# A change to a kernel

A Trainium2 kernel in raw Bass. Each change is traced through the code before it is run; then its result is given, and at the end why.

## The inputs

From the reference program:

~~~python
D_MODEL = 1024
BATCH = 1
SEQ = 512
DEPTH = 1
CONV_W = D_MODEL // 2
N_HEADS = 8
HEAD_DIM = (D_MODEL - CONV_W) // N_HEADS
ATTN_W = N_HEADS * HEAD_DIM
IN_COLS = 3 * CONV_W + 3 * ATTN_W
CONV_K = 3
D_FF = 2816
PLE_DIM = 256
DILATED_PAIRS = ((128, 1), (512, 4), (2048, 16))
BLOCK = 128
EPS = 1e-6
MIX_WIDTH = D_MODEL
A_HEADS = 4
A_DV = MIX_WIDTH // 2 // A_HEADS
A_DK = A_DV // 2
B_HEADS = 4
B_DV = MIX_WIDTH // 2 // B_HEADS
B_DK = B_DV // 2
A_QK = A_HEADS * A_DK
A_V = A_HEADS * A_DV
B_QK = B_HEADS * B_DK
B_V = B_HEADS * B_DV
GLA_RANK = 16
GLA_GATE_TEMP = 16.0
CONV_W_2 = 3
CHUNK = 64
IN_WIDTHS = (2 * A_QK, A_V, A_V, 4 * A_HEADS, B_QK, B_QK, B_V, B_V, 2 * GLA_RANK)
IN_COLS_2 = 2 * A_QK + A_V + A_V + 4 * A_HEADS + B_QK + B_QK + B_V + B_V + 2 * GLA_RANK
_drawn_inputs = setup_inputs
def setup_inputs(seed=0):
    out = dict(first_inputs(seed))
    for name, value in second_inputs(seed + 1).items():
        if name != "x":
            out[name + "_2"] = value
    return out
def setup_inputs(seed=0):
    import zlib
    import numpy as np
    out = dict(_drawn_inputs(seed))
    spreads = {}
    factors = {'conv_b': 7.12,
     'ffn_conv_b': 8.0,
     'g_ple': 6.096,
     'mlstm_conv_b_2': 4.954,
     'mlstm_norm_2': 3.201,
     'gla_b_2': 34.865,
     'ffn_conv_b_2': 6.084,
     'gla_norm_2': 5.644}
    for name, (base, spread) in spreads.items():
        noise = np.random.default_rng([zlib.crc32(name.encode()), seed]).standard_normal(out[name].shape)
        drawn = base * np.exp(spread * noise) if base else spread * noise
        out[name] = __import__('jax').numpy.asarray(drawn.astype(out[name].dtype))
    for name, factor in factors.items():
        out[name] = (out[name] * factor).astype(out[name].dtype)
    return out
~~~

## The kernel

This version passes the check below. Parts that the changes do not touch are left out, as marked.

~~~python
from contextlib import ExitStack
import concourse.bass as bass
from concourse import mybir
F32 = mybir.dt.float32
F32R = mybir.dt.float32r
ALU = mybir.AluOpType
ACT = mybir.ActivationFunctionType
P = 128
T = 512
NT = T // P
D = 1024
DK = D // P
# ... lines 13 to 17 left out
HD = 64
H2 = 4
DV = 128
UW = 8 * P
NS = 6
# ... lines 23 to 37 left out
NPRM = _param_columns()
class Stage:
    def __init__(self, sem, base):
        self.sem = sem
        self.base = base
UNITS = {}
# ... lines 44 to 49 left out
        UNITS[name] = (at, n)
# ... lines 51 to 56 left out
def tokens(j, n=1):
    return slice(j * P, (j + n) * P)
def build(nc, dram, out):
    ctx = ExitStack()
    with ctx:
        base = [(nc.sbuf_base + 63) // 64 * 64]
        def put(name, shape, dt, at=None):
            size = 4
            for s in shape[1:]:
                size *= s
            if at is None:
                at = base[0]
                base[0] += (size + 31) // 32 * 32
            return nc.alloc_sbuf_tensor_at(name, shape, dt, offset=at)
        KB = 1024
        X = put("X", [P, DK, T], F32)
# ... lines 73 to 75 left out
        A_at = base[0]
# ... lines 77 to 79 left out
        RAW = put("RAW", [P, NS, UW], F32)
        WL = put("WL", [P, NS, UW], F32R, WL_at)
        WH = put("WH", [P, NS, UW], F32R)
        TMP_at = base[0]
        TMP = put("TMP", [P, 4, T], F32)
        PAD = put("PAD", [P, 2, T + 2], F32)
        ACC = put("ACC", [P, T], F32)
        SQ = put("SQ", [P, 2, T], F32)
        RS = put("RS", [P, T], F32)
# ... lines 89 to 94 stand in the diff
        YL = put("YL", [P, DK, T], F32R, S_at + 16 * KB)
        YC = put("YC", [P, CK, T], F32, S_at + 8 * KB)
        QT = put("QT", [P, CK, T], F32, S_at + 32 * KB)
        KT = put("KT", [P, CK, T], F32, S_at + 40 * KB)
        V = put("V", [P, NT, CW], F32, S_at + 48 * KB)
        BT = put("BT", [P, H1, T], F32, S_at + 56 * KB)
        YA = put("YA", [P, NT, CW], F32, S_at + 72 * KB)
        SC = put("SC", [P, 2, T], F32, S_at + 80 * KB)
        PT = put("PT", [P, 2, T], F32, S_at + 84 * KB)
# ... lines 104 to 111 left out
        GH = put("GH", [P, DK, T], F32R, S_at)
        GL = put("GL", [P, DK, T], F32R, S_at + 16 * KB)
        R = S_at + 32 * KB
        VB = put("VB", [P, NT, CW], F32, R)
        YB = put("YB", [P, H2, T], F32, R + 8 * KB)
        AO = put("AO", [P, NT, CW], F32, R + 16 * KB)
        KQT = put("KQT", [P, 2, 2, T], F32, R + 24 * KB)
        XG = put("XG", [P, 2, T], F32, R + 32 * KB)
        SAB = put("SAB", [P, 2, 2, T], F32, R + 32 * KB)
        LVB = put("LVB", [P, 2, 2, T], F32, R + 40 * KB)
        STB = put("STB", [P, 2, T], F32, R + 44 * KB)
        LM = put("LM", [P, 7 * HD], F32, R + 48 * KB)
        AK = put("AK", [P, 2, T], F32, R + 52 * KB)
# ... lines 125 to 135 stand in the diff
        PS = ctx.enter_context(nc.psum_tensor("PS", [P, 8, T], F32))
        pb = [PS[:, i, :] for i in range(8)]
        def sem(name):
            return ctx.enter_context(nc.semaphore(name))
        def prm(name, i=0, rows=slice(0, P)):
            return PRM[rows, PCOLS[name] + i:PCOLS[name] + i + 1]
# ... lines 142 to 146 left out
        def ge(eng, s, v, more=0):
            if isinstance(s, Stage):
                s, more = s.sem, more + s.base
            eng.wait_ge(s, v + more)
        def wait(eng, s, i, per, v):
            if per * i + v > 0:
                ge(eng, s, per * i + v)
# ... lines 154 to 165 stand in the diff
        s_hi = sem("s_hi")
        s_split = sem("s_split")
        s_used = sem("s_used")
        s_xin = [sem(f"s_xin{i}") for i in range(4)]
# ... lines 170 to 193 left out
        for w in ("pad", "t1", "ta", "t3", "act", "up", "h", "sh", "sl"):
            s_chunk = sem(f"s_ffn_{w}")
            FS["ffn"][w], FS["ffn2"][w] = Stage(s_chunk, 0), Stage(s_chunk, FC)
        s_pin, s_ph, s_pl, s_pgt, s_sg, s_pm, s_ppj, s_pp = (
# ... lines 198 to 203 stand in the diff
        s_ybr = sem("s_ybr")
        s_y2p = sem("s_y2p")
        STAB = (TMP[:, 2:4, :], STB)
# ... lines 207 to 211 left out
        (s_sel, s_row, s_rw8, s_gabs, s_stk, s_stt, s_cols, s_dup, s_msk, s_gpr, s_lax, s_la, s_xg, s_lm) = (
            sem(f"s_{w}") for w in ("sel", "row", "rw8", "gabs", "stk", "stt", "cols", "dup", "msk", "gpr", "lax",
                                      "la", "xg", "lm"))
        s_vb, s_aof, s_dd, s_ee, s_lv, s_gs, s_gb, s_sad, s_sao, s_go, s_oc, s_ybq = (
            sem(f"s_{w}") for w in ("vb", "aof", "dd", "ee", "lv", "gs", "gb", "sad", "sao", "go", "oc", "ybq"))
        s_apad, s_a1, s_a3, s_aqk, s_br, s_va, s_zero = (
            sem(f"s_{w}") for w in ("apad", "a1", "a3", "aqk", "br", "va", "zero"))
        s_bc, s_ms2, s_ad, s_w, s_sw, s_mo, s_hb, s_hf, s_hst, s_gn, s_y2t, s_y2h, s_y2l = (
# ... lines 220 to 229 left out
        def _(sp):
            def load_x(k):
                sp.dma_start(X[:, k:k + 2, :], dram["x"][:, k:k + 2, :]).then_inc(s_xin[k // 2], 16)
            load_x(0)
            sp.dma_start(PRM[:], dram["params"]).then_inc(s_prm, 16)
            for u in range(NU):
                slot, width = u % NS, width_of(u)
                if u >= NS:
                    sp.wait_ge(s_used, u - NS + 1)
                sp.dma_start(RAW[:, slot, 0:width], dram["w"][u, :, 0:width]).then_inc(s_raw[slot], 16)
                if u < 3:
                    load_x(2 * u + 2)
                if u == 0:
                    sp.dma_start(CST[:], dram["consts"]).then_inc(s_cst, 16)
                if u == 3:
                    sp.dma_start(BT[:], dram["bias"]).then_inc(s_bt, 16)
# ... lines 246 to 250 left out
        def _(pool):
            def split(u):
                slot, width = u % NS, width_of(u)
                if u >= NS:
                    pool.wait_ge(s_used, u - NS + 1)
                pool.wait_ge(s_raw[slot], 16 * (u // NS + 1))
                nc.gpsimd.tensor_scalar(WH[:, slot, 0:width], RAW[:, slot, 0:width], 1.0, 1.0, ALU.mult, ALU.mult
                                        ).then_inc(s_hi, 1)
                pool.wait_ge(s_hi, u + 1)
                nc.gpsimd.tensor_tensor(WL[:, slot, 0:width], RAW[:, slot, 0:width],
                                        WH[:, slot, 0:width].bitcast(F32), ALU.subtract).then_inc(s_split, 1)
# ... lines 262 to 299 stand in the diff
                                        ALU.subtract).then_inc(s_y2p, 1)
            split_range(UNITS["wo2"][0] + NS, UNITS["ffn2"][0] + NS)
            def over_rms(n, mix, done, tiles):
# ... lines 303 to 310 left out
        def _(pe):
# ... lines 312 to 315 left out
            def ready(u):
                pe.wait_ge(s_split, u + 1)
# ... lines 318 to 326 left out
            def col_unit(u, o, hi, lo, each=None):
                return col_tiles(u, range(DK), range(DK), o, hi, lo, each)
# ... lines 329 to 438 left out
            nc.tensor.matmul(pb[0], INVD, ACC[:], start=True, stop=True).then_inc(s_ycms, 1)
# ... lines 440 to 450 left out
            for m in range(WB, DK):
                ready(UNITS["wo"][0] + m)
                ge(pe, s_x["ffn"], m - WB + 1)
                col_unit(UNITS["wo"][0] + m, pb[m % WB], YH, YL).then_inc(s_used, 1)
            def ffn(f, norm, down, free):
                S, u0 = FS[f], UNITS[f][0]
                def chunk(c):
                    for w, s in enumerate((S["pad"], S["up"])):
# ... lines 459 to 461 left out
                        col_unit(u, pb[2 * (c % FB) + w], AH, AL).then_inc(s_used, 1)
# ... lines 463 to 499 left out
            for m in range(DK):
                u = UNITS["pgate"][0] + m
                ready(u)
# ... lines 503 to 506 left out
                col_unit(u, pb[m % 2], AH, AL, s_gl["ple"] if m == 0 else None).then_inc(s_used, 1)
            def key_query_units(pair, bank):
                for n in range(2):
# ... lines 510 to 519 stand in the diff
                u = UNITS["bva"][0] + n
                ready(u)
                row_unit(u, n, GH, GL, each=s_gl["mix2"]).then_inc(s_used, 1)
            u = UNITS["small"][0]
            ready(u)
            pe.wait_ge(s_pgt, DK)
            col_unit(u, pb[0], GH, GL, s_gl["mix2"]).then_inc(s_used, 1)
            statistic("mix2", True, bank=2)
            for n in range(2, 4):
                u = UNITS["bvb"][0] + n - 2
                ready(u)
                row_unit(u, n, GH, GL).then_inc(s_used, 1)
                if n == 2:
                    pe.wait_ge(s_row, 1)
# ... lines 534 to 563 stand in the diff
                    kq = level(3 + m) if m < 6 else KQT[:, p, :, :]
                    for u in range(2):
                        c = slice(j * P + u * HD, j * P + (u + 1) * HD)
# ... lines 567 to 571 left out
                if n:
                    pe.wait_ge(s_sao, n)
                for l, c in ((2, tokens(j)), (1, tokens(j ^ 1)), (0, slice(2 * P, T) if j < 2 else slice(0, 2 * P))):
                    kq = level(l)
                    for hh in range(2):
                        r = slice(hh * HD, (hh + 1) * HD)
                        ins = nc.tensor.matmul(PS[:, 2 + hh, c], kq[r, 0, tokens(j)], kq[r, 1, c],
                                               start=True, stop=True)
                ins.then_inc(s_gb, 1)
            def mix_step(n):
                p, j = divmod(n, NT)
# ... lines 583 to 591 stand in the diff
                        ins = nc.tensor.matmul(PS[:, 6 + hh, tokens(i)], SAB[:, n % 2, hh, tokens(i)],
# ... lines 593 to 621 stand in the diff
            def stabilisers(h):
                if h == 0:
                    pe.wait_ge(s_zero, 32)
# ... lines 625 to 631 left out
            def lstm_scores(n):
                h, j = divmod(n, NT)
                hp, ht = (h % 2) * HD, h // 2
                if n == 0:
                    pe.wait_ge(s_aqk, 4)
                    pe.wait_ge(s_sao, 2 * NT)
                if n >= 2:
                    pe.wait_ge(s_sw, 2 * (n - 1))
                nc.tensor.matmul(pb[2 + n % 2], AK[hp:hp + HD, ht, tokens(j)], AQ[hp:hp + HD, ht, :],
                                 start=True, stop=True).then_inc(s_ms2, 1)
# ... lines 642 to 648 stand in the diff
                    pe.wait_ge(s_sw, 2 * n + d + 1)
                    tiles = range(j, NT) if d == 0 else range(0, j + 1)
                    for i in tiles:
                        m = NT * d + i
                        first = j == (0 if d == 0 else i) and m % 3 == 0
                        ins = nc.tensor.matmul(state_bank(d, i), WT[:, n % 2, d, tokens(i)], VA[:, j, h, :],
                                               start=first, stop=(j == NT - 1), skip_group_check=True)
                ins.then_inc(s_mo, 1)
            def output_gate(n):
                m, third = divmod(n, 3)
                u = UNITS["br"][0] + m
                if third == 0:
                    ready(u)
# ... lines 662 to 668 stand in the diff
                    ins.then_inc(s_used, 1)
            def turn_output(n):
                if n < H2:
# ... lines 672 to 676 left out
                src = YB[:, n, :] if n < H2 else YM[:, n - H2, :]
# ... lines 678 to 720 left out
            for m in range(WB, DK):
                ready(u0 + m)
                pe.wait_ge(s_mix, m - WB + 1)
                col_unit(u0 + m, pb[m % WB], YH, YL).then_inc(s_used, 1)
# ... lines 725 to 729 left out
        def _(act):
            n_ac = [0]
            def link(ins):
                n_ac[0] += 1
                ins.then_inc(s_ac, 1)
                act.wait_ge(s_ac, n_ac[0])
            A = nc.scalar.activation
            def norm_tile(n, gain, i, per, j, hi, x=None, split=True):
                src = at(X, i, j, per) if x is None else x
# ... lines 739 to 756 left out
            def head_root(u):
                act.wait_ge(s_hms, u + 1)
                q = u < CK
                A(SC[:, u % 2, :], pb[2 + u % 2], ACT.Sqrt, bias=EPS64_C if q else EPS_C,
                  scale=1.0 if q else 1.0 / HD).then_inc(s_hsd, 1)
# ... lines 762 to 797 left out
            for n in range(steps + 1):
# ... lines 799 to 803 left out
                if n >= 1:
# ... lines 805 to 809 left out
                    A(PT[:, m % 2, 0:w], pb[4 + m % 2][:, 0:w], ACT.Copy).then_inc(s_ptc, 1)
# ... lines 811 to 820 left out
            A(TMP[:, 3, :], pb[0], ACT.Sqrt, bias=EPS_C, scale=float(D) / CW).then_inc(s_ycsd, 1)
            for j in range(CK):
                act.wait_ge(s_yn, j + 1)
                A(YH[:, j, :], SC[:, j % 2, :], ACT.Copy).then_inc(s_ynh, 1)
            act.wait_ge(s_yt, 1)
            act.wait_ge(s_yl, CK)
            for b in range(CK):
                A(YH[:, CK + b, :], pb[4 + b], ACT.Copy, scale=prm("g_oa", b)).then_inc(s_yh, 1)
# ... lines 829 to 832 left out
            def ffn(f, norm, func, down):
                S = FS[f]
                norm_root(norm)
                def chunk(i, j):
                    wait(act, S["pad"], i, 2, j + 1)
                    wait(act, S["h"], i, 2, j - 1)
                    A(TMP[:, j, :], PAD[:, j, 0:T], ACT.Identity, bias=prm_at("fcb" + sfx, 0, i, 2, j),
                      scale=prm_at("fcw" + sfx, 0, i, 2, j)).then_inc(S["t1"].sem, 1)
                    wait(act, S["t3"], i, 2, j + 1)
                    A(TMP[:, j, :], TMP[:, j, :], func).then_inc(S["act"].sem, 1)
                    wait(act, S["h"], i, 2, j + 1)
                    A(at(SH, i, j, 2), TMP[:, 2 + j, :], ACT.Copy).then_inc(S["sh"].sem, 1)
# ... lines 845 to 848 left out
                if f == "ffn":
                    ge(act, S["sl"], FC)
                    act.dma_start(PIN[:], dram["p"]).then_inc(s_pin, 16)
                    act.wait_ge(s_pin, 16)
                    for q in range(2):
                        A(PH[:, q, :], PIN[:, q, :], ACT.Copy).then_inc(s_ph, 1)
# ... lines 855 to 865 left out
            for m in range(DK):
# ... lines 867 to 870 left out
                A(PP[:, m, :], pb[PBANK[m % 4]], ACT.Copy).then_inc(s_pp, 1)
                if m == 3:
                    norm_root("ple")
                    act.dma_start(SAB[64:96, 1, 1, :], dram["gla_w"]).then_inc(s_sel, 16)
            for m in range(DK + 2):
                if m < DK:
                    act.wait_ge(s_pgt, m + 1)
                    A(SG[:, m, :], TMP[:, m % 2, :], ACT.Sigmoid).then_inc(s_sg, 1)
                if m >= 2:
# ... lines 880 to 885 stand in the diff
            link(A(ROW[1], SQ[32:40, 0, :], ACT.Identity, bias=prm("gfb", 0, slice(32, 40))))
            link(A(ROW[2], ROW[1], ACT.Abs))
            link(A(ROW[2], ROW[2], ACT.Exp, scale=-1.0))
# ... lines 889 to 921 stand in the diff
                d = DIST[p][l % 2].rearrange("p d (n s w) -> p d n s w", s=2, w=b)
                A(d[:, :, :, 0, :], d[:, :, :, 0, :], ACT.Exp, scale=-1.0 / 16.0)
                A(d[:, :, :, 1, :], d[:, :, :, 1, :], ACT.Exp, scale=1.0 / 16.0).then_inc(s_ee, 1)
            def conv_first_tap(m):
                dst = (AQ if m < 2 else AK)[:, m % 2, :]
                act.wait_ge(s_apad, m + 1)
                A(dst, PAD[:, 0, 0:T], ACT.Identity, bias=prm("mcb", m), scale=prm("mcw", m)).then_inc(s_a1, 1)
# ... lines 929 to 932 left out
            def heads_out(p):
                act.wait_ge(s_go, NT * (p + 1))
                act.wait_ge(s_lv, NL * (p + 1))
                A(YB[:, 2 * p:2 * p + 2, :], PS[:, 6:8, :], ACT.Copy).then_inc(s_oc, 1)
            def far_copied(n):
                act.wait_ge(s_gb, n + 1)
                if n >= 2:
                    act.wait_ge(s_go, n - 1)
# ... lines 941 to 960 stand in the diff
                for m in taps.get(l, ()):
# ... lines 962 to 980 stand in the diff
                    A(YH[:, H2 + m, :], BR[:, m, :], ACT.Copy).then_inc(s_y2h, 1)
            def high_turned(heads):
                for m in heads:
                    act.wait_ge(s_y2t, H2 + m + 1)
                    A(YH[:, m, :], pb[TBANK[H2 + m]], ACT.Copy, scale=prm("mnorm", m)).then_inc(s_y2h, 1)
            def stabilisers_copied(h):
                act.wait_ge(s_bc, h + 1)
                act.wait_ge(s_ybq, 1)
# ... lines 989 to 991 left out
                for d in range(2):
                    A(STAB[h % 2][:, d, :], pb[d], ACT.Copy).then_inc(s_bcc, 1)
# ... lines 994 to 1000 left out
            for n in range(NT * H2 + 1):
                if n < NT * H2:
# ... lines 1003 to 1005 left out
                    for d in range(2):
# ... lines 1007 to 1011 left out
                        A(WT[:, n % 2, d, tokens(j)], WT[:, n % 2, d, tokens(j)], ACT.Exp).then_inc(s_w, 1)
# ... lines 1013 to 1025 left out
                if n == 3 * H2 + 1:
# ... lines 1027 to 1029 left out
                    act.wait_ge(s_ybq, 2)
                    A(MSS[:, 0:3 * NT], MSS[:, 0:3 * NT], ACT.Sqrt, bias=EPS_C, scale=1.0 / DV).then_inc(s_gn, 1)
# ... lines 1032 to 1037 left out
            act.wait_ge(s_ybq, 3)
            A(MSS[:, 3 * NT:], MSS[:, 3 * NT:], ACT.Sqrt, bias=EPS_C, scale=1.0 / DV).then_inc(s_gn, 1)
            high_turned(range(3, 4))
            for m in range(DK):
                act.wait_ge(s_used, UNITS["wo2"][0] + m + 1)
                norm_tile("post", None, m // 2, 2, m % 2, None, x=pb[m % WB], split=False)
                A(MIX[:, m, :], pb[m % WB], ACT.Copy, scale=prm("post2", m)).then_inc(s_mix, 1)
# ... lines 1045 to 1049 left out
        def _(dve):
            V_ = nc.vector
            n_vc = [0]
            def link(ins):
                n_vc[0] += 1
                ins.then_inc(s_vc, 1)
                dve.wait_ge(s_vc, n_vc[0])
            def low(n, gain, i, per, j, hi, lo):
# ... lines 1058 to 1180 left out
            def ffn(f, norm, down):
# ... lines 1182 to 1184 left out
                def up(i, j):
                    wait(dve, s_used, i, 4, u0 + 2 * j + 2)
                    wait(dve, S["sl"], i, 2, j - 1)
                    V_.tensor_tensor(TMP[:, 2 + j, :], pb[2 * ((2 * i + j) % FB) + 1], RS[:], ALU.mult).then_inc(S["up"].sem, 1)
                def chunk(i, j):
# ... lines 1190 to 1197 left out
                    V_.scalar_tensor_tensor(t, PAD[:, j, 1:T + 1], prm_at("fcw" + sfx, FC, i, 2, j), t,
                                            ALU.mult, ALU.add).then_inc(S["ta"].sem, 1)
                    wait(dve, S["ta"], i, 2, j + 1)
                    V_.scalar_tensor_tensor(t, PAD[:, j, 2:T + 2], prm_at("fcw" + sfx, 2 * FC, i, 2, j), t,
                                            ALU.mult, ALU.add).then_inc(S["t3"].sem, 1)
# ... lines 1203 to 1209 left out
                    V_.tensor_tensor(at(SL, i, j, 2), TMP[:, 2 + j, :], at(SH, i, j, 2).bitcast(F32),
                                     ALU.subtract).then_inc(S["sl"].sem, 1)
# ... lines 1212 to 1236 left out
            for m in range(DK + 2):
                if m < DK:
# ... lines 1239 to 1241 left out
                    V_.tensor_tensor(TMP[:, m % 2, :], pb[m % 2], RS[:], ALU.mult).then_inc(s_pgt, 1)
                if 1 <= m <= DK:
# ... lines 1244 to 1247 left out
                    V_.tensor_tensor(X[:, n, :], X[:, n, :], SG[:, n, :], ALU.add).then_inc(s_x["mix2"].sem, 1)
                if m >= 2:
                    g4(m - 2)
            link(V_.memset(PAD[:, :, T + 1:T + 2], 0.0))
            norm_reciprocal("mix2", 2)
# ... lines 1253 to 1271 stand in the diff
                dve.wait_ge(s_used, UNITS[f"kq{pair}"][0] + 2)
# ... lines 1273 to 1289 stand in the diff
            dve.wait_ge(s_lm, 16)
            def distance(p, l):
                b = (BIG + SMALL)[l]
                if l == 0:
                    dve.wait_ge(s_xg, 2 * (p + 1))
                if l >= 2:
                    dve.wait_ge(s_lv, NL * p + l - 1)
                x = CUM[p].rearrange("p d (n w) -> p (d n) w", w=2 * b)
                ref = x[:, :, b - 1:b].to_broadcast([P, T // b, 2 * b])
                V_.tensor_tensor(DIST[p][l % 2].rearrange("p d (n w) -> p (d n) w", w=2 * b), x, ref,
                                 ALU.subtract).then_inc(s_dd, 1)
            def decayed(p, l):
# ... lines 1302 to 1304 left out
                if l == 0:
                    dve.wait_ge(s_dup, 2 * (p + 1))
# ... lines 1307 to 1316 left out
            def conv_tile(m):
                dve.wait_ge(s_used, UNITS["aqk"][0] + m + 1)
                if m:
                    dve.wait_ge(s_a3, m)
                V_.tensor_tensor(PAD[:, 0, 1:T + 1], pb[4 + m % 2], RS[:], ALU.mult).then_inc(s_apad, 1)
                dst = (AQ if m < 2 else AK)[:, m % 2, :]
                dve.wait_ge(s_apad, m + 1)
# ... lines 1324 to 1326 left out
                V_.scalar_tensor_tensor(dst, PAD[:, 0, 2:T + 2], prm("mcw", 8 + m), dst,
                                        ALU.mult, ALU.add).then_inc(s_a3, 1)
            masked = TMP[:, 0:2, 0:7 * HD]
            def near_summed(n):
# ... lines 1331 to 1336 left out
                dve.wait_ge(s_sao, n + 1)
                for u in range(2):
                    r = slice(u * HD, (u + 1) * HD)
                    ins = V_.tensor_reduce(SAB[r, n % 2, :, j * P + u * HD:j * P + (u + 1) * HD],
                                           masked[r].rearrange("p h (m c) -> p h c m", c=HD),
                                           mybir.AxisListType.X, ALU.add)
                ins.then_inc(s_sad, 1)
                dve.wait_ge(s_sad, n + 1)
            distance(0, 0)
            distance(0, 1)
            for l in range(NL):
# ... lines 1348 to 1358 stand in the diff
            for l in range(NL):
                decayed(1, l)
                if l + 2 < NL:
# ... lines 1362 to 1370 left out
            def gated(h):
                for i in range(NT):
                    ins = V_.scalar_tensor_tensor(YM[:, h, tokens(i)], YM[:, h, tokens(i)],
                                                  MSS[:, NT * h + i:NT * h + i + 1], AO[:, i, tokens(h)],
                                                  ALU.mult, ALU.mult)
                ins.then_inc(s_ym, 1)
            dve.wait_ge(s_oc, 2)
            for h in range(H2):
                ins = head_squares(YB, h, BSS, TMP[:, 2, :])
                if h < H2 - 1:
# ... lines 1381 to 1387 stand in the diff
            dve.wait_ge(s_go, 2 * NT)
            def exponents(n):
                h, j = divmod(n, NT)
# ... lines 1391 to 1394 left out
                for d in range(2):
                    c = CG[:, j, d, h + H2 * d:h + H2 * d + 1]
                    V_.scalar_tensor_tensor(WT[:, n % 2, d, tokens(j)], STAB[h % 2][:, d, tokens(j)], c, NEG[:, d, :],
                                            ALU.add, ALU.add).then_inc(s_ad, 1)
# ... lines 1399 to 1416 left out
            def state_sum(h):
# ... lines 1418 to 1424 left out
                if h >= 2:
                    ins.then_inc(s_ybq, 1)
            def gate_read(m):
                dve.wait_ge(s_used, UNITS["br"][0] + m + 1)
# ... lines 1429 to 1435 left out
            def low_turned(heads):
                for m in heads:
                    dve.wait_ge(s_y2h, H2 + m + 1)
                    V_.scalar_tensor_tensor(YL[:, m, :], pb[TBANK[H2 + m]], prm("mnorm", m),
                                            YH[:, m, :].bitcast(F32), ALU.mult, ALU.subtract).then_inc(s_y2l, 1)
            for n in range(NT * H2 + 1):
# ... lines 1442 to 1453 left out
                if n == 3 * H2 + 2:
                    yb_gated(range(3, 4))
                    dve.wait_ge(s_gn, 2)
# ... lines 1457 to 1487 left out
def _masks(np):
# ... lines 1489 to 1495 left out
    log = np.where(seen > 0, np.log(np.maximum(seen, 1)), -1e30)
    slopes = 2.0 ** -(8.0 * np.arange(1, H1 + 1) / H1)
    bias = (log[:, None] - slopes[None, :, None] * np.maximum(dist, 0)[:, None]).astype(np.float32)
    masks = np.zeros((P, 7, HD), np.float32)
# ... lines 1500 to 1524 left out
def _layout(np, a):
# ... lines 1526 to 1532 left out
    aqk, av, ao, ag, bq, bk, bv, br, blr = (w2[:, o[i]:o[i + 1]] for i in range(9))
    small = np.zeros((D, P), w2.dtype)
# ... lines 1535 to 1547 left out
    prm = np.zeros((P, NPRM), np.float32)
    def put(name, v, rows=slice(0, P)):
        prm[rows, PCOLS[name]:PCOLS[name] + v.shape[1]] = v
# ... lines 1551 to 1553 left out
    for name, src in (("g_mix", "g_mix"), ("g_ffn", "g_ffn"), ("g_ple", "g_ple"), ("pre2", "norm_mix_pre_2"),
                      ("post2", "norm_mix_post_2"), ("fpre2", "norm_ffn_pre_2"), ("fpost2", "norm_ffn_post_2"),
                      ("g_oc", "g_out_conv"), ("g_oa", "g_out_attn"), ("cb", "conv_b"), ("mcb", "mlstm_conv_b_2"),
                      ("fcb", "ffn_conv_b"), ("fcb2", "ffn_conv_b_2"), ("mnorm", "mlstm_norm_2"),
                      ("gnorm", "gla_norm_2")):
        put(name, cols(g(src).reshape(-1)))
    for name, src in (("cw", "conv_w"), ("mcw", "mlstm_conv_w_2"), ("fcw", "ffn_conv_w"), ("fcw2", "ffn_conv_w_2")):
# ... lines 1561 to 1568 left out
def kernel(**inputs):
# ... lines 1570 to 1573 left out
    w, gw, prm = _layout(np, a)
    consts, bias, masks, sel, neg = _masks(np)
# ... lines 1576 to 1580 left out
    dram = {k: nc.dram_tensor(f"in_{k}", v.shape, F32, kind="ExternalInput").ap() for k, v in arrays.items()}
# ... lines 1582 to 1586 left out
~~~

## The check

Each version is built for the chip and then run in the instruction-level simulator with its race detector on. The run must end, and the outputs must be finite and agree with the reference within bounds. A version can fail by a data race, a semaphore race, a deadlock, NaN or inf, wrong values, a read of memory that it has not written, or a refusal by the build. The simulator fills memory that was never written with NaN and refuses most reads of bytes that still belong to an earlier tile. The race detector takes semaphore waits and drains, with what follows from them, as order. Queue order serves between TensorE's matmuls and transposes, except in the row-tile case below; on another engine it does not order a compute instruction's write after an earlier compute instruction's read, whatever the distance. It also counts as data races, when nothing orders them, two engines on one PSUM bank and 32-partition quadrant, reads included; two matmuls from different row tiles of one tiling mode into one bank and quadrant; and two Pool instructions in which different Q7 cores both read or both write the same 16 partitions, the cores being counted from each operand's start partition. A wait on an engine's compute instruction covers its earlier compute instructions. Most reads of SBUF or PSUM bytes last written under another tensor's name are refused, padding included.

## Change 1, to the kernel above

~~~diff
--- before.py
+++ after.py
@@ -89,6 +89,11 @@
         PRM = put("PRM", [P, NPRM], F32)
         CST = put("CST", [P, 3, P], F32)
         COL = put("COL", [P, 256], F32)
+        VA_at = base[0]
+        VA = put("VA", [P, NT, H2, DV + 1], F32)
+        STK = put("STK", [P, T], F32)
+        SEL = put("SEL", [P, 8 * P], F32)
+        NEG = put("NEG", [P, 2, P], F32)
         assert base[0] <= nc.sbuf_usable_end, (base[0], nc.sbuf_usable_end)
         IDENT, INVD, BONE = (CST[:, i, :] for i in range(3))
         YH = put("YH", [P, DK, T], F32R, S_at)
@@ -125,11 +130,9 @@
         LVS = put("LVS", [P, 7, 2, T], F32, A_at)
         AQ = put("AQ", [P, 2, T], F32, A_at + 28 * KB)
         BR = put("BR", [P, H2, T], F32, A_at)
-        VA = put("VA", [P, NT, H2, DV + 1], F32, A_at + 8 * KB)
         NUM = put("NUM", [P, 2 * NT, DV + 1], F32, A_at + 17 * KB)
         YM = put("YM", [P, H2, T], F32, R + 24 * KB)
-        SEL = put("SEL", [P, 8 * P], F32, R + 48 * KB)
-        NEG = put("NEG", [P, 2, P], F32, R + 32 * KB)
+        ROWS = put("ROWS", [P, 4, T], F32, VA_at)
         WT = put("WT", [P, 2, 2, T], F32, R + 36 * KB)
         MIX = put("MIX", [P, DK, T], F32, S_at + 32 * KB)
         MIX2 = put("MIX2", [P, DK, T], F32, A_at)
@@ -154,12 +157,13 @@
         CG = COL[:, 0:128].rearrange("p (t g r) -> p t g r", t=NT, g=4)
         BSS, MSS, DN, NRM = COL[:, 128:144], COL[:, 144:160], COL[:, 164:172], COL[:, 172:204]
         CUM = (XG, YB[:, 2:4, :])
-        GATE = ((TMP[:, 2, :], TMP[:, 3, :]), (TMP[:, 0, :], TMP[:, 1, :]),
-                (AQ[:, 0, :], AQ[:, 1, :]), (AK[:, 0, :], AK[:, 1, :]))
+        LOGS = (TMP[:, 0:2, :], AQ[:])
+        MINS = (TMP[:, 2:4, :], AK[:])
+        GBANK = (2, 3, 0, 1)
         DIST = ((TMP[:, 2:4, :], AO[:, 0:2, :]), (TMP[:, 2:4, :], KQT[:, 0, :, :]))
         def level(l):
             return LVB[:, l, :, :] if l < 2 else LVS[:, l - 2, :, :]
-        ROW = (AQ[0:8, 0, :], AQ[0:8, 1, :], AK[0:8, 0, :], AK[0:8, 1, :])
+        ROW = tuple(ROWS[0:8, i, :] for i in range(4))
         MROWS = (PAD[0:8, 1, 0:T], SQ[0:8, 0, :])
         EPS_C, EPS64_C, ONE_C = prm("eps", 0), prm("eps", 1), prm("eps", 2)
         s_raw = [sem(f"s_raw{i}") for i in range(NS)]
@@ -198,6 +202,7 @@
             sem(f"s_{w}") for w in ("pin", "ph", "pl", "pgt", "sg", "pm", "ppj", "pp"))
         s_gr = sem("s_gr")
         s_gx = sem("s_gx")
+        s_gm = sem("s_gm")
         s_brr, s_bsr, s_ym, s_yg = sem("s_brr"), sem("s_bsr"), sem("s_ym"), sem("s_yg")
         s_ysr = sem("s_ysr")
         s_num = sem("s_num")
@@ -262,38 +267,18 @@
             def split_range(first, end):
                 for u in range(first, end):
                     split(u)
-            def split_unit(name, n):
-                split(UNITS[name][0] + n)
             split_range(0, UNITS["wo"][0] + NS)
             pool.wait_ge(s_ysr, 1)
             for i in range(NT):
                 nc.gpsimd.tensor_tensor(YA[:, i, :], YA[:, i, :], YS[:, i:i + 1].to_broadcast([P, CW]), ALU.mult
                                         ).then_inc(s_yan, 1)
-            split_range(UNITS["wo"][0] + NS, UNITS["bva"][0])
-            split_unit("bva", 0)
-            split_unit("bva", 1)
-            split_unit("small", 0)
-            split_unit("bvb", 0)
-            split_unit("bvb", 1)
-            split_unit("kq0", 0)
-            split_unit("kq0", 1)
-            for n in range(4):
-                split_unit("ao", n)
-            split_unit("kq1", 0)
-            split_unit("kq1", 1)
-            split_unit("aqk", 0)
-            split_unit("aqk", 1)
-            split_unit("aqk", 2)
-            split_unit("aqk", 3)
-            split_unit("av", 0)
-            for n in range(1, 4):
-                split_unit("av", n)
+            split_range(UNITS["wo"][0] + NS, UNITS["br"][0] + 2)
             pool.wait_ge(s_bsr, 1)
             for h in range(H2):
                 y = YB[:, h, :].rearrange("p (i c) -> p i c", i=NT)
                 r = BSS[:, NT * h:NT * h + NT].rearrange("p (i o) -> p i o", o=1).to_broadcast([P, NT, DV])
                 nc.gpsimd.tensor_tensor(y, y, r, ALU.mult).then_inc(s_ybr, 1)
-            split_range(UNITS["br"][0], UNITS["wo2"][0] + NS)
+            split_range(UNITS["br"][0] + 2, UNITS["wo2"][0] + NS)
             for m in range(H2):
                 pool.wait_ge(s_y2h, m + 1)
                 nc.gpsimd.tensor_tensor(YL[:, H2 + m, :], BR[:, m, :], YH[:, H2 + m, :].bitcast(F32),
@@ -510,10 +495,10 @@
                     u = UNITS[f"kq{pair}"][0] + n
                     ready(u)
                     col_unit(u, pb[bank + n], GH, GL).then_inc(s_used, 1)
-            def decay_gates(pair, bank):
+            def decay_gates(pair):
                 for n in range(2):
                     h = 2 * pair + n
-                    nc.tensor.matmul(pb[bank + n], SAB[64:96, 1, 1, h * P:(h + 1) * P], SQ[64:96, 0, :],
+                    nc.tensor.matmul(pb[GBANK[h]], SAB[64:96, 1, 1, h * P:(h + 1) * P], SQ[64:96, 0, :],
                                      start=True, stop=True).then_inc(s_gpr, 1)
             ge(pe, s_sd["ple"], 1)
             for n in range(2):
@@ -534,30 +519,25 @@
                     pe.wait_ge(s_sel, 16)
                     ge(pe, s_sd["mix2"], 1)
                     pe.wait_ge(s_rcd, 2)
-                    decay_gates(0, 2)
-            pe.wait_ge(s_row, 1)
+                    decay_gates(0)
+                    decay_gates(1)
+            pe.wait_ge(s_gr, H2)
             key_query_units(0, 0)
             pe.wait_ge(s_vb, NT)
             for n in range(4):
                 u = UNITS["ao"][0] + n
                 ready(u)
                 row_unit(u, n, GH, GL).then_inc(s_used, 1)
-            pe.wait_ge(s_stk, 1)
-            pe.wait_ge(s_gr, 2)
-            for t in range(NT):
-                ins = nc.tensor.transpose(pb[3][:, tokens(t)], SAB[:, 1, 0, tokens(t)], IDENT)
-            ins.then_inc(s_stt, 1)
+            pe.wait_ge(s_dup, 2)
+            key_query_units(1, 0)
             def level_step(n):
                 p, j = divmod(n, NT)
                 if j == 0:
                     pe.wait_ge(s_lv, NL * (p + 1))
-                    pe.wait_ge(s_dup, 2 * (p + 1))
                 if n == 0:
-                    pe.wait_ge(s_gr, 2)
+                    pe.wait_ge(s_dup, 4)
+                if n == NT:
                     pe.wait_ge(s_cols, 1)
-                if n == 1:
-                    pe.wait_ge(s_aof, NT)
-                    decay_gates(1, 4)
                 if n:
                     pe.wait_ge(s_msk, n)
                 for m in range(7):
@@ -583,9 +563,10 @@
                 pe.wait_ge(s_sad, n + 1)
                 pe.wait_ge(s_sao, n + 1)
                 if j == 0:
-                    pe.wait_ge(s_aof, NT)
                     if p:
-                        pe.wait_ge(s_oc, p)
+                        pe.wait_ge(s_va, NT + 1)
+                    else:
+                        pe.wait_ge(s_aof, NT)
                 for hh in range(2):
                     h = 2 * p + hh
                     for i in range(NT):
@@ -593,29 +574,31 @@
                                                VB[:, j, h * DV:(h + 1) * DV], start=(i == 0 and j == 0),
                                                stop=(i == NT - 1 and j == NT - 1), skip_group_check=True)
                 ins.then_inc(s_go, 1)
-            for p in range(2):
-                if p:
-                    pe.wait_ge(s_gr, H2)
-                    key_query_units(1, 4)
-                    for m in range(4):
-                        u = UNITS["aqk"][0] + m
-                        ready(u)
-                        if m < 2:
-                            pe.wait_ge(s_dup, 4)
-                        else:
-                            pe.wait_ge(s_apad, m - 1)
-                        col_unit(u, pb[4 + m % 2], GH, GL).then_inc(s_used, 1)
+            def level_steps(p):
                 for j in range(NT + 1):
                     if j < NT:
                         level_step(NT * p + j)
                     if j:
                         mix_step(NT * p + j - 1)
+            level_steps(0)
+            pe.wait_ge(s_sao, NT)
+            pe.wait_ge(s_stk, 1)
+            for t in range(NT):
+                ins = nc.tensor.transpose(pb[3][:, tokens(t)], STK[:, tokens(t)], IDENT)
+            ins.then_inc(s_stt, 1)
+            for m in range(4):
+                u = UNITS["aqk"][0] + m
+                ready(u)
+                if m >= 2:
+                    pe.wait_ge(s_apad, m - 1)
+                col_unit(u, pb[4 + m % 2], GH, GL).then_inc(s_used, 1)
             pe.wait_ge(s_apad, 4)
-            pe.wait_ge(s_oc, 2)
+            pe.wait_ge(s_oc, 1)
             for n in range(4):
                 u = UNITS["av"][0] + n
                 ready(u)
                 row_unit(u, n, GH, GL).then_inc(s_used, 1)
+            level_steps(1)
             def state_bank(d, i):
                 n = NT * d + i
                 return PS[:, 4 + n // 3, (n % 3) * (DV + 1):(n % 3 + 1) * (DV + 1)]
@@ -642,7 +625,7 @@
             def lstm_mix(n):
                 h, j = divmod(n, NT)
                 if n == 0:
-                    pe.wait_ge(s_va, NT + 1)
+                    pe.wait_ge(s_oc, 2)
                 if j == 0 and h:
                     pe.wait_ge(s_num, h)
                 for d in range(2):
@@ -662,7 +645,7 @@
                     if m:
                         pe.wait_ge(s_brr, m)
                     else:
-                        pe.wait_ge(s_va, NT + 1)
+                        pe.wait_ge(s_oc, 2)
                 ks = (range(0, 3), range(3, 6), range(6, 8))[third]
                 ins = col_tiles(u, ks, ks, pb[7], GH, GL, start=(third == 0), stop=(third == 2))
                 if third == 2:
@@ -880,6 +863,22 @@
                     norm_tile("mix2", "pre2", (m - 2) // 2, 2, m % 2, GH)
             norm_root("mix2", 2)
             A(RC, pb[3][:, 0:NT], ACT.Sqrt, bias=EPS_C).then_inc(s_rcd, 1)
+            act.dma_start(LM[:], dram["masks"]).then_inc(s_lm, 16)
+            act.dma_start(SEL[:], dram["selectors"]).then_inc(s_zero, 16)
+            act.dma_start(NEG[:], dram["negmask"]).then_inc(s_zero, 16)
+            def gate_abs(g):
+                act.wait_ge(s_gm, g + 1)
+                A(LOGS[g // 2][:, g % 2, :], pb[GBANK[g]], ACT.Abs, bias=prm("glab", g)).then_inc(s_gr, 1)
+            def gate_exp(p):
+                act.wait_ge(s_gr, 2 * (p + 1))
+                A(LOGS[p], LOGS[p], ACT.Exp, scale=-1.0).then_inc(s_gx, 1)
+            def gate_log(p):
+                act.wait_ge(s_gx, p + 1)
+                A(LOGS[p], LOGS[p], ACT.Ln, bias=ONE_C).then_inc(s_lax, 1)
+            for g in range(H2):
+                gate_abs(g)
+            gate_exp(0)
+            gate_exp(1)
             act.wait_ge(s_row, 1)
             rows = slice(0, 8)
             A(ROW[0], SQ[rows, 0, :], ACT.Identity, bias=prm("gib", 0, rows)).then_inc(s_gabs, 1)
@@ -889,33 +888,19 @@
             def stack_rows():
                 act.wait_ge(s_gabs, 2)
                 for g, src in enumerate((ROW[2], ROW[1], SQ[rows, 1, :], ACC[rows, :])):
-                    ins = A(SAB[32 * g:32 * g + 8, 1, 0, :], src, ACT.Copy)
+                    ins = A(STK[32 * g:32 * g + 8, :], src, ACT.Copy)
                 ins.then_inc(s_stk, 1)
             def gate_columns():
                 act.wait_ge(s_stt, 1)
                 link(A(CG, pb[3].rearrange("p (t g r) -> p t g r", t=NT, g=4)[:, :, :, 0:8], ACT.Copy))
                 A(CG[:, :, 2:4, :], CG[:, :, 2:4, :], ACT.Exp, scale=-1.0).then_inc(s_cols, 1)
-            def gate_exp(h):
-                gate, log = GATE[h]
-                act.wait_ge(s_gpr, h + 1)
-                A(gate, pb[2 * (h // 2) + 2 + h % 2], ACT.Identity, bias=prm("glab", h)).then_inc(s_gr, 1)
-                act.wait_ge(s_gr, h + 1)
-                link(A(log, gate, ACT.Abs))
-                A(log, log, ACT.Exp, scale=-1.0).then_inc(s_gx, 1)
-            def gate_log(h):
-                act.wait_ge(s_gx, h + 1)
-                A(GATE[h][1], GATE[h][1], ACT.Ln, bias=ONE_C).then_inc(s_lax, 1)
-            gate_exp(0)
-            gate_exp(1)
-            A(ROW[2], ROW[2], ACT.Ln, bias=ONE_C[rows]).then_inc(s_rw8, 1)
             gate_log(0)
             gate_log(1)
+            A(ROW[2], ROW[2], ACT.Ln, bias=ONE_C[rows]).then_inc(s_rw8, 1)
             act.wait_ge(s_rc, 2)
             act.wait_ge(s_used, UNITS["bvb"][0] + 2)
             for t in range(NT):
                 A(VB[:, t, :], pb[4 + t], ACT.Copy, scale=RC[:, t:t + 1]).then_inc(s_vb, 1)
-            stack_rows()
-            act.dma_start(LM[:], dram["masks"]).then_inc(s_lm, 16)
             def decay_step(p, l):
                 g, b = NL * p + l, (BIG + SMALL)[l]
                 act.wait_ge(s_dd, g + 1)
@@ -941,20 +926,15 @@
                 A(SAB[:, n % 2, :, :], PS[:, 2:4, :], ACT.Copy).then_inc(s_sao, 1)
             for l in range(NL):
                 decay_step(0, l)
-            gate_columns()
             act.wait_ge(s_used, UNITS["ao"][0] + 4)
             act.wait_ge(s_lv, NL)
             for t in range(NT):
                 A(AO[:, t, :], pb[4 + t], ACT.Sigmoid, scale=RC[:, t:t + 1]).then_inc(s_aof, 1)
-            far_copied(0)
-            gate_exp(2)
-            gate_exp(3)
-            far_copied(1)
-            gate_log(2)
-            gate_log(3)
-            far_copied(2)
-            far_copied(3)
+            stack_rows()
+            for n in range(NT):
+                far_copied(n)
             heads_out(0)
+            gate_columns()
             taps = {3: (0,), 6: (1,), 8: (2, 3)}
             for l in range(NL):
                 decay_step(1, l)
@@ -962,19 +942,15 @@
                     conv_first_tap(m)
             for m in range(4):
                 conv_gate(m)
-            for n in range(NT, 2 * NT):
-                far_copied(n)
-            heads_out(1)
-            act.wait_ge(s_sad, 2 * NT)
-            act.wait_ge(s_go, 2 * NT)
-            act.dma_start(SEL[:], dram["selectors"]).then_inc(s_zero, 16)
-            act.dma_start(NEG[:], dram["negmask"]).then_inc(s_zero, 16)
-            act.wait_ge(s_ybq, 1)
-            A(BSS, BSS, ACT.Sqrt, bias=EPS_C, scale=1.0 / DV).then_inc(s_gn, 1)
             act.wait_ge(s_used, UNITS["av"][0] + 4)
             for t in range(NT):
                 A(VA[:, t, :, 0:DV], pb[4 + t].rearrange("p (h c) -> p h c", h=H2), ACT.Copy,
                   scale=RC[:, t:t + 1]).then_inc(s_va, 1)
+            for n in range(NT, 2 * NT):
+                far_copied(n)
+            heads_out(1)
+            act.wait_ge(s_ybq, 1)
+            A(BSS, BSS, ACT.Sqrt, bias=EPS_C, scale=1.0 / DV).then_inc(s_gn, 1)
             def high_gated(heads):
                 for m in heads:
                     act.wait_ge(s_yg, m + 1)
@@ -1253,19 +1229,24 @@
             rows = slice(0, 8)
             dve.wait_ge(s_used, UNITS["small"][0] + 1)
             V_.tensor_tensor(SQ[:, 0, :], pb[0], RS[:], ALU.mult).then_inc(s_row, 1)
-            V_.memset(SAB[:, 1, 0, :], 0.0)
-            dve.wait_ge(s_rw8, 1)
-            LF, IG, B, BRV = ROW[3], ROW[0], SQ[rows, 1, :], ACC[rows, :]
-            CF, CB, MF, MB = ROW[2], ROW[1], *MROWS
-            link(V_.scalar_tensor_tensor(LF, ROW[1], 0.0, ROW[2], ALU.min, ALU.subtract))
-            V_.tensor_tensor_scan(B, LF, LF, 0.0, ALU.add, ALU.min)
-            link(V_.tensor_tensor_scan(BRV[:, ::-1], LF[:, ::-1], LF[:, ::-1], 0.0, ALU.add, ALU.min))
-            V_.tensor_tensor(CF, IG, B, ALU.subtract)
-            link(V_.tensor_tensor(CB, IG, BRV, ALU.subtract))
-            V_.tensor_tensor_scan(MF, CF, CF, 0.0, ALU.max, ALU.max)
-            link(V_.tensor_tensor_scan(MB[:, ::-1], CB[:, ::-1], CB[:, ::-1], 0.0, ALU.max, ALU.max))
-            V_.tensor_tensor(B, B, MF, ALU.add)
-            V_.tensor_tensor(BRV, BRV, MB, ALU.add).then_inc(s_gabs, 1)
+            V_.memset(STK[:], 0.0)
+            def gate_low(g):
+                dve.wait_ge(s_gpr, g + 1)
+                V_.tensor_scalar(MINS[g // 2][:, g % 2, :], pb[GBANK[g]], prm("glab", g), 0.0, ALU.add, ALU.min
+                                 ).then_inc(s_gm, 1)
+            def gate_rows():
+                dve.wait_ge(s_rw8, 1)
+                LF, IG, B, BRV = ROW[3], ROW[0], SQ[rows, 1, :], ACC[rows, :]
+                CF, CB, MF, MB = ROW[2], ROW[1], *MROWS
+                link(V_.scalar_tensor_tensor(LF, ROW[1], 0.0, ROW[2], ALU.min, ALU.subtract))
+                V_.tensor_tensor_scan(B, LF, LF, 0.0, ALU.add, ALU.min)
+                link(V_.tensor_tensor_scan(BRV[:, ::-1], LF[:, ::-1], LF[:, ::-1], 0.0, ALU.add, ALU.min))
+                V_.tensor_tensor(CF, IG, B, ALU.subtract)
+                link(V_.tensor_tensor(CB, IG, BRV, ALU.subtract))
+                V_.tensor_tensor_scan(MF, CF, CF, 0.0, ALU.max, ALU.max)
+                link(V_.tensor_tensor_scan(MB[:, ::-1], CB[:, ::-1], CB[:, ::-1], 0.0, ALU.max, ALU.max))
+                V_.tensor_tensor(B, B, MF, ALU.add)
+                V_.tensor_tensor(BRV, BRV, MB, ALU.add).then_inc(s_gabs, 1)
             def projected(pair, bank):
                 dve.wait_ge(s_used, UNITS[f"kq{pair}"][0] + 1)
                 V_.tensor_tensor(KQT[:, pair, 0, :], pb[bank], RS[:], ALU.mult).then_inc(s_dup, 1)
@@ -1273,17 +1254,18 @@
                 V_.scalar_tensor_tensor(KQT[:, pair, 1, :], pb[bank + 1], 0.125, RS[:], ALU.mult, ALU.mult
                                         ).then_inc(s_dup, 1)
             def cumulated(g):
-                dve.wait_ge(s_lax, g + 1)
-                gate, L = GATE[g]
                 p, d = divmod(g, 2)
-                c = CUM[p][:, d, :]
-                link(V_.scalar_tensor_tensor(L, gate, 0.0, L, ALU.min, ALU.subtract))
+                dve.wait_ge(s_lax, p + 1)
+                dve.wait_ge(s_gm, g + 1)
+                c, low, log = CUM[p][:, d, :], MINS[p][:, d, :], LOGS[p][:, d, :]
                 if d == 0:
-                    V_.tensor_tensor_scan(c, L, L, 0.0, ALU.add, ALU.min).then_inc(s_xg, 1)
+                    V_.tensor_tensor_scan(c, low, log, 0.0, ALU.add, ALU.subtract).then_inc(s_xg, 1)
                 else:
                     V_.memset(c[:, 0:1], 0.0)
-                    V_.tensor_tensor_scan(c[:, 1:T], L[:, 0:T - 1], L[:, 0:T - 1], 0.0,
-                                          ALU.add, ALU.min).then_inc(s_xg, 1)
+                    V_.tensor_tensor_scan(c[:, 1:T], low[:, 0:T - 1], log[:, 0:T - 1], 0.0,
+                                          ALU.add, ALU.subtract).then_inc(s_xg, 1)
+            for g in range(H2):
+                gate_low(g)
             cumulated(0)
             cumulated(1)
             projected(0, 0)
@@ -1348,11 +1330,14 @@
                 decayed(0, l)
                 if l + 2 < NL:
                     distance(0, l + 2)
+            gate_rows()
+            cumulated(2)
+            cumulated(3)
+            projected(1, 0)
             for n in range(NT):
                 near_summed(n)
-                if n >= 2:
-                    cumulated(n)
-            projected(1, 4)
+            dve.wait_ge(s_stk, 1)
+            V_.memset(VA[:, :, :, DV:DV + 1], 1.0).then_inc(s_va, 1)
             tiles = {2: (0,), 5: (1,), 8: (2, 3)}
             distance(1, 0)
             distance(1, 1)
@@ -1381,7 +1366,6 @@
                     link(ins)
             ins.then_inc(s_ybq, 1)
             dve.wait_ge(s_gb, 2 * NT)
-            V_.memset(VA[:, :, :, DV:DV + 1], 1.0).then_inc(s_va, 1)
             dve.wait_ge(s_gn, 1)
             V_.reciprocal(BSS, BSS).then_inc(s_bsr, 1)
             dve.wait_ge(s_zero, 32)
~~~

### Trace

**1. Hunks in order.**
- Allocations: VA, STK, SEL and NEG get bytes of their own. ROWS aliases VA_at.
- Views: GATE becomes LOGS/MINS/GBANK, and ROW moves from AQ/AK to ROWS. Semaphore s_gm is new.
- Pool: one `split_range` up to br+2, with s_bsr waited after it.
- PE: all four decay gates go to banks 2,3,0,1. kq1 goes to banks 0,1 before level 0. Transposes read STK after level_steps(0). aqk and av precede level_steps(1). lstm_mix and output_gate wait for s_oc 2.
- ACT: LM/SEL/NEG DMAs come early; gate_abs works gate by gate, gate_exp and gate_log on pairs; stack_rows, gate_columns and VA copies move.
- DVE: gate_low, gate_rows and a fused scan are added; cumulated(2,3) and projected(1,0) come before near_summed; the VA memset moves.

**2. Space.** VA is 4·4·129·4 = 8256 B, STK 2048, SEL 4096, NEG 1024: growth of 15424 B. S_at, A_at, the PRM width and `sbuf_usable_end` are not printed, so no total can be formed. The assert guards it; nothing printed shows it failing. ROWS is 8192 B, inside VA's 8256.

**3. Unit order.** Pool used to split bva, small, bvb, kq0, ao, kq1, aqk, av one at a time, with `s_hi >= u+1` demanding index order. PE still uses that order. br+1 needs s_used up to aqk3, which waits for nothing from s_bsr. br+2 onward follows s_bsr, and s_bsr needs only level_steps(1). No cycle.

**4. Gate banks.** `decay_gates(0)` and `(1)` follow s_row 1 (bank 0 read), `s_sd["mix2"]` (bank 2), s_rcd 2 (bank 3) and the earlier s_pgt 8 (bank 1). Do DVE and ACT meet on one bank? DVE gate_low(g) waits for s_gpr g+1; ACT gate_abs(g) waits for s_gm g+1, when DVE is already on another bank. PE then waits `s_gr, H2` before kq0 enters banks 0,1. Closed.

**5. Gate arithmetic.** min(x+b,0) and ln(1+exp(-|x+b|)) give log-sigmoid as low − log. The scan `ALU.add, ALU.subtract` computes (low + state) − log. The old scan's (L + state) min L gave the same sum because L ≤ 0. gate_exp waits for s_gr 2 or 4, gate_log for s_gx, cumulated for s_lax and s_gm. One PSUM input and one pointer scalar are legal on VectorE.

**6. TMP, AQ, AK reuse.** distance(0,0) overwrites MINS[0] in TMP[2:4] after s_xg 2, which covers both scans. `masked` overwrites LOGS[0] later. AQ is A_at+28..32 KB, beyond LVS's 28 KB. conv_first_tap writes AQ/AK after s_apad, raised by DVE after its scans 2 and 3. YB[:,2:4] holds CUM[1] until heads_out(1), which waits for s_lv 2·NL.

**7. ROWS under VA.** ACT writes ROW[0..2] and DVE writes ROW[3] before any read. gate_rows waits for s_rw8. Can the DVE memset of VA hit rows still being copied? stack_rows waits for s_gabs 2 (one ACT and one DVE increment, both needed), its last copy raises s_stk, and `dve.wait_ge(s_stk, 1)` precedes the memset. ACT's own VA writes follow `s_stt`, which PE raised after s_stk, so ACT's earlier reads are ordered too. The memset column and columns 0:DV are disjoint.

**8. STK.** DVE clears all 128 partitions and ACT overwrites 32g..32g+8 after s_gabs 2, which covers the memset. The transpose waits for s_stk. Every byte was written as STK.

**9. Early DMAs.** SEL and NEG have fresh bytes; both raise s_zero and the waiters ask for 32. LM lands at S_at+80 KB; the tenants there in the gated stage are left out. The DMA follows the mix2 root, whose statistic needs all eight updated X tiles, so the printed SG uses are over. No racing reader is printed.

**10. Level 0.** Which banks hold near scores? The old level_step(0) ran without s_aof while ao filled banks 4–7, and far scores use 2,3, so near scores fit only 0,1; their lines are left out. kq1 enters 0,1 after s_dup 2 and n = 0 waits for s_dup 4. Banks 2,3 are free by s_gr 4. mix_step(0) waits for s_aof 4 before 6,7.

**11. Middle.** Transposes into bank 3 wait for s_sao 4. aqk m=0,1 write banks 4,5, freed by s_aof 4; m=2,3 wait for s_apad 1,2. av writes 4–7 after s_apad 4 and s_oc 1.

**12. Level 1.** n = 4 waits for s_lv 18, s_cols 1 (bank 3 read) and s_msk 4. Its banks are 0–3, so ACT's pending VA reads of 4–7 do not meet it. mix_step(4) writes 6,7 after s_va 5, meaning all four ACT copies and the memset. The removed s_oc 1 wait was taken before av.

**13. Tail.** lstm_mix uses banks 4,5,6 and output_gate bank 7, both after s_oc 2, when heads_out(1) has read 6,7. VA is already ordered by s_va 5. BR overlaps LVS, whose last reads precede s_oc 2.

**14. Deadlock trial.** DVE: decayed(0), gate_rows (s_rw8, raised early), projected(1,0) (kq1 needs s_vb and s_dup 2), near_summed(0). ACT: AO, stack_rows (s_gabs, already given), far_copied 0..3, heads_out(0), gate_columns. PE: level_steps(0), s_sao 4, transposes, aqk. conv_tile(0) then gets aqk0; conv_tile(3) gets aqk3 after s_apad 2; ACT's taps at l = 3, 6, 8 need only distances already issued and s_apad, which conv_tile raises before it waits for s_a1. av waits for s_oc 1, given. The VA copies precede far_copied(4), matching PE. No cycle.

**15. Distance(1,1).** It writes KQT[:,0] after near_summed(3), whose s_sao 4 follows PE's last pair-0 reads.

**16. Weighing.** No printed order is missing. The riskiest new access is VA written over ROWS; `dve.wait_ge(s_stk, 1)` and s_stt close it. What remains is the unprinted space limit and LM's former tenants. The forecast is a pass.

Verdict before the run: it passes the check (chance of passing: 79 in 100).

### Result

The version passed the check. It also gave the right result on a Trainium2 chip.

## Why change 1 passed

A near version failed with a data race:

~~~text
PsumBankConflict: PSUM bank conflict (core 0): Activation READ(PS) and the earlier DVE READ(PS) both use PSUM bank 2, partitions 0-31, and nothing orders them: the earlier instruction is DVE instruction #479 and engine Activation is only synchronized with DVE instructions through #477.
[cut]
~~~

From that version to this one:

~~~diff
--- before.py
+++ after.py
@@ -523,5 +523,4 @@
                     decay_gates(1)
             pe.wait_ge(s_gr, H2)
-            pe.wait_ge(s_gm, H2)
             key_query_units(0, 0)
             pe.wait_ge(s_vb, NT)
@@ -869,5 +868,5 @@
             act.dma_start(NEG[:], dram["negmask"]).then_inc(s_zero, 16)
             def gate_abs(g):
-                act.wait_ge(s_gpr, g + 1)
+                act.wait_ge(s_gm, g + 1)
                 A(LOGS[g // 2][:, g % 2, :], pb[GBANK[g]], ACT.Abs, bias=prm("glab", g)).then_inc(s_gr, 1)
             def gate_exp(p):
~~~

The easiest place to break is the split of each decay gate between two engines. For one bank `pb[GBANK[g]]`, DVE's `gate_low` reads the PSUM result for the min, and ACT's `gate_abs` reads the same bank for the Abs. Both depend on the same matmul, so waiting for it does not keep them apart.

The line that does is `act.wait_ge(s_gm, g + 1)` in `gate_abs`. s_gm is raised by `gate_low(g)`, so ACT enters the bank when DVE has left it. PE's `pe.wait_ge(s_gr, H2)` then covers both readers before kq0 writes banks 0 and 1, because each s_gr increment follows its s_gm. That makes the near version's extra `pe.wait_ge(s_gm, H2)` unnecessary.

The near version had `act.wait_ge(s_gpr, g + 1)`. Its message names an ACT read and an earlier DVE read of bank 2, with ACT synchronized with DVE only through #477 and not #479. Since GBANK[0] is 2, the pair is likely `gate_low(0)` and `gate_abs(0)`.

The rule that two readers of one bank and quadrant must be ordered comes from the check and the message. The Trainium skill's "PSUM — Partial Sum Buffer" page agrees: ScalarE and VectorE reads together raised the collision error. The near version on a chip: not run.

The trace in hindsight. Step 4 decided it: it asked whether DVE and ACT meet on a bank and closed this with the s_gm wait. One step overstates. Step 3: "s_bsr needs only level_steps(1)"; DVE also takes `dve.wait_ge(s_oc, 2)` before the squares that lead to s_bsr, so ACT's heads_out(1) is needed too. The no-cycle finding stands.

Step 16 ranked another access as riskiest; the near run shows the shared gate banks were the tested danger. The space limit (step 2), LM's former tenants (step 9) and the near-score banks (step 10) rested on left-out lines, and step 3 on the unprinted unit order. The result settles the build's space assert and, for the check, the other three.

To carry over. When a change makes VectorE and ScalarE both read one matmul result from PSUM, check that one reader waits for the other's semaphore, not just for the matmul's, since two reads of the same bank and quadrant already conflict.
